# A change to a kernel

A Trainium2 kernel in raw Bass. Each change is traced through the code before it is run; then its result is given, and at the end why.

## The inputs

From the reference program:

~~~python
D_MODEL = 1024
BATCH = 1
SEQ = 1024
DEPTH = 1
N_META = 16
HEAD_DIM = 64
ATTN_HEADS = 8
ATTN_WIDTH = ATTN_HEADS * HEAD_DIM
CONV_WIDTH = D_MODEL - ATTN_WIDTH
CONV_GROUPS = CONV_WIDTH // HEAD_DIM
CONV_K = 3
BLOCK_Q = 128
N_EXPERT_GROUPS = 4
EXPERTS_PER_GROUP = 8
N_EXPERTS = N_EXPERT_GROUPS * EXPERTS_PER_GROUP
TOP_K = 2
D_EXPERT = 512
EXPERT_BLOCK = 128
EPS = 1e-6
MASK_VALUE = -1e30
SPLIT_SIZES = (ATTN_WIDTH, ATTN_WIDTH, ATTN_WIDTH, ATTN_HEADS, CONV_WIDTH, CONV_WIDTH, CONV_WIDTH)
PROJ_COLS = sum(SPLIT_SIZES)
SPLIT_POINTS = tuple(int(p) for p in np.cumsum(SPLIT_SIZES)[:-1])
kernel_name = "hymba_fox_shortconv_hiermoe_block"
_drawn_inputs = setup_inputs
def setup_inputs(seed: int = 0) -> dict:
    key = jax.random.key(seed)
    ks = jax.random.split(key, 20)
    def nrm(k, shape, scale):
        return jax.random.normal(k, shape, jnp.float32) * scale
    return {
        "x": nrm(ks[0], (BATCH, SEQ, D_MODEL), 1.0),
        "meta_tokens": nrm(ks[1], (N_META, D_MODEL), 1.0),
        "norm_mix_g": 1.0 + nrm(ks[2], (DEPTH, D_MODEL), 0.02),
        "w_in": nrm(ks[3], (DEPTH, D_MODEL, PROJ_COLS), D_MODEL ** -0.5),
        "b_forget": jax.random.uniform(ks[4], (DEPTH, ATTN_HEADS), jnp.float32, 1.0, 5.0),
        "q_norm_g": 1.0 + nrm(ks[5], (DEPTH, HEAD_DIM), 0.02),
        "k_norm_g": 1.0 + nrm(ks[6], (DEPTH, HEAD_DIM), 0.02),
        "conv_w": nrm(ks[7], (DEPTH, CONV_K, CONV_WIDTH), CONV_K ** -0.5),
        "attn_out_g": 1.0 + nrm(ks[8], (DEPTH, ATTN_WIDTH), 0.02),
        "conv_out_g": 1.0 + nrm(ks[9], (DEPTH, CONV_WIDTH), 0.02),
        "w_out": nrm(ks[10], (DEPTH, D_MODEL, D_MODEL), D_MODEL ** -0.5),
        "norm_ffn_g": 1.0 + nrm(ks[11], (DEPTH, D_MODEL), 0.02),
        "w_router_group": nrm(ks[12], (DEPTH, D_MODEL, N_EXPERT_GROUPS), D_MODEL ** -0.5),
        "b_router_group": nrm(ks[13], (DEPTH, N_EXPERT_GROUPS), 0.01),
        "w_router_expert": nrm(ks[14], (DEPTH, D_MODEL, N_EXPERTS), D_MODEL ** -0.5),
        "b_router_expert": nrm(ks[15], (DEPTH, N_EXPERTS), 0.01),
        "w_gate": nrm(ks[16], (DEPTH, N_EXPERTS, D_MODEL, D_EXPERT), D_MODEL ** -0.5),
        "w_up": nrm(ks[17], (DEPTH, N_EXPERTS, D_MODEL, D_EXPERT), D_MODEL ** -0.5),
        "w_down": nrm(ks[18], (DEPTH, N_EXPERTS, D_EXPERT, D_MODEL), D_EXPERT ** -0.5),
    }
def setup_inputs(seed=0):
    import zlib
    import numpy as np
    out = dict(_drawn_inputs(seed))
    spreads = {}
    factors = {'q_norm_g': 3.452,
     'k_norm_g': 3.147,
     'attn_out_g': 3.227,
     'conv_out_g': 3.105,
     'norm_ffn_g': 2.898,
     'b_router_group': 6.689,
     'b_router_expert': 5.342}
    for name, (base, spread) in spreads.items():
        noise = np.random.default_rng([zlib.crc32(name.encode()), seed]).standard_normal(out[name].shape)
        drawn = base * np.exp(spread * noise) if base else spread * noise
        out[name] = __import__('jax').numpy.asarray(drawn.astype(out[name].dtype))
    for name, factor in factors.items():
        out[name] = (out[name] * factor).astype(out[name].dtype)
    return out
~~~

## The kernel

This version passes the check below. Parts that the changes do not touch are left out, as marked.

~~~python
import concourse.bass as bass
from concourse import mybir
from contextlib import ExitStack
F32 = mybir.dt.float32
BF16 = mybir.dt.bfloat16
I32 = mybir.dt.int32
U32 = mybir.dt.uint32
F32R = mybir.dt.float32r
ALU = mybir.AluOpType
ACT = mybir.ActivationFunctionType
AX = mybir.AxisListType
P = 128
D = 1024
KT = D // P
T = 1024
NT = T // P
# ... lines 17 to 19 left out
HD = 64
AW = H * HD
# ... lines 22 to 27 left out
NE = 32
# ... lines 29 to 33 left out
MAX_OVER = 2 * T // P - 1
COLS = NE + MAX_OVER + 11
LAST = NE + MAX_OVER + 3
HALF = 64
FIXED = 2
NOWHERE = 1 << 20
WC = 8 + NE
STEPS = T // P
TABC = STEPS * NE
TABW = TABC + 8
DEAL, RUN = 16, P // 16
VC = AW // 2
CT_AT, V_FIRST = 3, 5
HH = H // 2
# ... lines 48 to 50 left out
BASE = 16512
class Plan:
    def __init__(self, nc, at, end):
        self.nc, self.at, self.end = nc, at, end
    def __call__(self, name, shape, dt=F32):
        n = 1
        for s in shape[1:]:
            n *= s
        size = n * (2 if dt == BF16 else 4)
        t = self.nc.alloc_sbuf_tensor_at(name, list(shape), dt, offset=self.at)
        self.at += -(-size // 32) * 32
        assert self.at <= self.end, (name, self.at, self.end)
        return t
# ... lines 64 to 77 left out
R7, R6 = NT - 1, NT - 2
# ... lines 79 to 134 left out
def build(nc, x, meta, g_mix, w_in, b_forget, gq, gk, conv_w, g_attn, g_conv, w_out, g_ffn,
          w_rg, b_rg, w_re, b_re, w_gate, w_up, w_down, out):
    ctx = ExitStack()
    with ctx:
        def sem(name):
            return ctx.enter_context(nc.semaphore(name))
        top = BASE + 212864
        small = Plan(nc, BASE, BASE + 24000)
# ... lines 143 to 178 left out
        gratio = small("gratio", [P, 1])
        gden = small("gden", [P, 1])
        rk2 = small("rk2", [P, 2, NE])
        rank = small("rank", [P, 2])
        over7 = small("over7", [P, 2, 7])
# ... lines 184 to 191 stand in the diff
        bexp = small("bexp", [P, COLS], I32)
        plan = small("plan", [P, 3], I32)
        idxg = small("idxg", [P, 2], I32)
        idxs = small("idxs", [P, 2], I32)
        A0 = small.at
# ... lines 197 to 201 left out
        p.at = x_at + 4 * KT * AW
        conv_at = p.at
        conv = p("conv", [P, CT, T])
        v_at = p.at
# ... lines 206 to 212 left out
        p.at = qT_at + 66560
# ... lines 214 to 262 left out
        zx = Plan(nc, conv_at, v_at)("zx", [P, NT, D // 2])
        Z0, K0, Q0, VB = CT + 1, CT + 3, CT + 5, CT + 6
        head_chunk = {("K", 0): K0, ("K", 1): K0 + 1, ("Q", 0): Q0, ("Q", 1): VB + 1}
        n_chunks = CT + 8
# ... lines 267 to 276 stand in the diff
        u2 = a_("u2", [P, D])
        u2Th = a_("u2Th", [P, KT, P], F32R)
        u2Tl = a_("u2Tl", [P, KT, P], F32R)
        gffn_b = a_("gffn_b", [P, D])
        woh = a_("woh", [P, CT, D], F32R)
        wol = a_("wol", [P, CT, D], F32R)
        probs = a_("probs", [P, 2, 2, KEYS])
        metas = a_("metas", [P, H, META])
        metamin = a_("metamin", [P, H])
        pT_odd = a_("pT_odd", [P, 2 * (NT + 1) * P])
        lgc = a_("lgc", [WC, P])
# ... lines 288 to 295 stand in the diff
        aT = Plan(nc, b_.at, v_at)("aT", [P, CT, P])
# ... lines 297 to 299 left out
        oc = Plan(nc, conv_at, v_at - 4 * 2 * D)
# ... lines 301 to 314 left out
        rowf = oc("rowf", [1, COLS])
        odd = oc("odd", [1, COLS // 2, 2])
        is_small = oc("is_small", [1, COLS])
# ... lines 318 to 320 left out
        w_ = Plan(nc, v_at, top)
        wg = w_("wg", [P, 2, KT, F])
        wu = w_("wu", [P, 2, KT, F])
        wd = w_("wd", [P, 2, FT, D])
        raw = {"g": wg, "u": wu, "d": wd}
# ... lines 326 to 332 stand in the diff
        xh2, xh1 = f_("xh_second", [P, KT, P], F32R), f_("xh_first", [P, KT, P], F32R)
        xl2, xl1 = f_("xl_second", [P, KT, P], F32R), f_("xl_first", [P, KT, P], F32R)
        xh, xl = [xh1, xh2], [xl1, xl2]
        ha = Plan(nc, f_.at, conv_at)("ha", [P, FT, HALF])
# ... lines 337 to 349 stand in the diff
        def buf(job, width, rows=P):
            at = 3 * 512 * side(job)
# ... lines 352 to 363 stand in the diff
        gmix_in = sem("gmix_in")
# ... lines 365 to 382 left out
        pool_step = sem("pool_step")
# ... lines 384 to 424 left out
        rows_out = sem("u2_rows_out")
        h1_out = sem("h1_rows_out")
# ... lines 427 to 429 left out
        slot_ready = sem("slot_ready")
# ... lines 431 to 436 stand in the diff
        routing_operands = sem("routing_operands_ready")
        gate_exp = sem("gate_exp")
# ... lines 439 to 441 left out
        xg_in = [sem("xg_in_0"), sem("xg_in_1")]
# ... lines 443 to 447 left out
        done_with = {m: [sem(f"done_with_{m}_{s}") for s in range(2)] for m in "gud"}
# ... lines 449 to 453 left out
        y_taken = sem("y_taken")
        ys_out = [sem("ys_out_0"), sem("ys_out_1")]
# ... lines 456 to 465 stand in the diff
            eng.wait_ge(used[side(job)], uses(job))
# ... lines 467 to 514 left out
        def _(sp):
            w_in_k = w_in.rearrange("(k p) c -> p k c", p=P)
            def load_x(n):
                t = toks[n]
                src = meta[:, :] if t == NT else x[P * t:P * (t + 1), :]
# ... lines 520 to 550 left out
            for i in range(NT):
# ... lines 552 to 558 left out
                if i == 0:
                    sp.wait_ge(wol_ready, CT)
                else:
                    sp.wait_ge(h1_out, 16 * i)
                    sp.wait_ge(u2_ready, i)
                sp.dma_start(h1b[:, :], dram_part[P * i:P * (i + 1), :]).then_inc(xr_in, 16)
            sp.wait_ge(pv_done, UNITS)
            for e in range(2):
                sp.dma_start(wg[:, e, :, :], w_gate[e].rearrange("(p k) f -> p k f", p=P)).then_inc(wg_in[e], 16)
                sp.dma_start(wu[:, e, :, :], w_up[e].rearrange("(p k) f -> p k f", p=P)).then_inc(wu_in[e], 16)
                if e:
                    wait_x_made(sp, ("L", NT - 1))
                sp.dma_start(wd[:, e, :, :], w_down[e].rearrange("(p k) f -> p k f", p=P)).then_inc(wd_in[e], 16)
            def load_matrix(m, e, b, s):
                src = {"g": w_gate, "u": w_up, "d": w_down}[m]
                sp.wait_ge(done_with[m][s], b // 2 + counted[m][s])
                sp.dma_start(raw[m][:, s, :, :], src[e].rearrange("o (p k) f -> p (o k) f", p=P)
                             ).then_inc(w_in_sems[m][s], 16)
            sp.wait_ge(route_ready, 1)
            sp.wait_ge(blocks_ready, 1)
# ... lines 579 to 592 left out
            load_matrix("g", second, last, 1)
# ... lines 594 to 609 stand in the diff
            def then(ins):
                count[0] += 1
                ins.then_inc(pool_step, 1)
                pool.wait_ge(pool_step, count[0])
            then(nc.gpsimd.memset(eps_b[:], EPS))
            then(nc.gpsimd.memset(ident[:], 0.0))
            nc.gpsimd.affine_select(out=ident[:], in_=ident[:], compare_op=ALU.not_equal, fill=1.0, base=0,
                                    pattern=[[-1, P]], channel_multiplier=1).then_inc(consts, 1)
# ... lines 618 to 621 left out
            then(nc.gpsimd.affine_select(out=maskf[:], in_=maskf[:], compare_op=ALU.is_ge, fill=NEG, base=0,
                                         pattern=[[-1, P]], channel_multiplier=1))
            then(nc.gpsimd.affine_select(out=sel[:].rearrange("h c (r d) -> h c r d", r=2),
                                         in_=sel[:].rearrange("h c (r d) -> h c r d", r=2),
                                         compare_op=ALU.not_equal, fill=1.0, base=0,
                                         pattern=[[-2, CT], [-1, 2], [0, HD]], channel_multiplier=1))
            then(nc.gpsimd.affine_select(out=tri[:], in_=tri[:], compare_op=ALU.is_ge, fill=0.0, base=0,
                                         pattern=[[1, P]], channel_multiplier=-1))
            then(nc.gpsimd.affine_select(out=tris[:], in_=tris[:], compare_op=ALU.is_gt, fill=0.0, base=0,
                                         pattern=[[1, P]], channel_multiplier=-1))
            for n in range(2):
                then(nc.gpsimd.memset(blockones[HD * n:HD * (n + 1), HD * n:HD * (n + 1)], 1.0 / HD))
            then(nc.gpsimd.iota(iota128[:], pattern=[[1, P]], base=0, channel_multiplier=0,
                                allow_small_or_imprecise_dtypes=True))
# ... lines 636 to 646 stand in the diff
            pool.dma_start(gattnT[:, :], g_attn.rearrange("(k p) -> p k", p=P), **slow).then_inc(params, 16)
# ... lines 648 to 654 left out
            pool.dma_start(br_b[:, 0:NG], b_rg.partition_broadcast(P)).then_inc(params, 16)
# ... lines 656 to 662 stand in the diff
                pool.dma_start(zx[:, ts, :], x_tiles[:, ts, cols]).then_inc(zx_in[part][n], 16)
# ... lines 664 to 678 left out
            for n in (1, 0):
# ... lines 680 to 686 left out
                for h in range(H // 2):
# ... lines 688 to 699 stand in the diff
            dealt_rows = dram_slots.rearrange("(c a k) n -> a c (k n)", c=RUN, a=DEAL)
            for i in range(NT):
                if 0 < i < NT - 1:
# ... lines 703 to 721 stand in the diff
            pool.wait_ge(pool_step, count[0])
            nc.gpsimd.iota(expert[:, :], pattern=[[0, 1]], base=0, channel_multiplier=1,
                           allow_small_or_imprecise_dtypes=True).then_inc(codes_ready, 1)
            nc.gpsimd.iota(codes[:, :], pattern=[[NE, STEPS]], base=-TABC, channel_multiplier=1,
                           allow_small_or_imprecise_dtypes=True).then_inc(codes_ready, 1)
            nc.gpsimd.iota(over_no[:, :], pattern=[[1, STEPS - 1]], base=0, channel_multiplier=0,
# ... lines 728 to 761 stand in the diff
                nc.gpsimd.tensor_copy(idxg[:, s:s + 1], column(b, bcol)).then_inc(idx_ready, 1)
                pool.wait_ge(idx_ready, n_idx)
                pool.sem_inc(pool_pass, 1)
# ... lines 765 to 780 stand in the diff
            gather(2, 0, 3)
            gather(3, 1, 4)
# ... lines 783 to 804 stand in the diff
            def start(job):
# ... lines 806 to 918 left out
            def extra(kind, i):
# ... lines 920 to 1140 left out
            pairs_from = pe.value_load(plan[0:1, 0:1], min_val=2, max_val=LAST)
# ... lines 1142 to 1174 left out
        def _(act):
            count = [0]
            A = nc.scalar.activation
            def then(ins):
                count[0] += 1
                ins.then_inc(act_step, 1)
                act.wait_ge(act_step, count[0])
# ... lines 1182 to 1219 left out
            act.wait_ge(consts, 2)
            act.wait_ge(params, 16 * NPAR)
            A(ones64[:, :], blockones[:, :], ACT.Copy).then_inc(exact_ready, 1)
            A(selr[:, :, :], sel[:, :, :], ACT.Copy).then_inc(exact_ready, 1)
            A(wrh[:, :, :], wr[:, :, :], ACT.Copy).then_inc(exact_ready, 1)
            act.wait_ge(consts, 2)
            def conv_root(c):
# ... lines 1227 to 1233 left out
                A(rsb[:, :], rsb[:, :], ACT.Exp, scale=-0.5).then_inc(rsb_ready, 1)
            for c in range(CT):
# ... lines 1236 to 1240 left out
                A(csb[:, :].rearrange("p (j n) -> p j n", j=3), ps[:, b0:b0 + 3, 0:(T + 2) // 3],
                  ACT.Copy).then_inc(used[side(job)], 1)
# ... lines 1243 to 1248 left out
            for n, t in enumerate(toks):
# ... lines 1250 to 1252 left out
                A(v[0:r, t, VC:], ps[0:r, b0, 0:AW - VC], ACT.Copy)
                A(fz[0:r, t, :], ps[0:r, b0, AW - VC:AW - VC + H], ACT.Copy).then_inc(used[side(job)], 1)
                if n == 1:
                    conv_root(CT - 1)
# ... lines 1257 to 1263 stand in the diff
            act.wait_ge(f_ready, 1)
            then(A(fe[:, :, :], fe[:, :, :], ACT.Exp, scale=-1.0))
            A(fe[:, :, :], fe[:, :, :], ACT.Ln, bias=one_b[:, :]).then_inc(fe_ready, 1)
            high_chunk(K0)
            def copy_values(t):
                job, r = ("V", t, 0), rows(t)
                wait_made(act, job)
                A(v[0:r, t, 0:VC], ps[0:r, 3 * side(job), 0:VC], ACT.Copy).then_inc(used[side(job)], 1)
            def copy_heads(n):
# ... lines 1273 to 1277 left out
                own = slice(HH // 2 * part, HH // 2 * (part + 1))
                dst = kT[:, own, slice(*u_cols(t))] if kind == "K" else qT[:, own, P * t:P * (t + 1)]
                A(dst, turned_heads(n).rearrange("p (h n) -> p h n", h=HH // 2)[:, :, 0:r],
                  ACT.Copy).then_inc(heads_out, 1)
            for n, job in enumerate(qk):
# ... lines 1283 to 1291 left out
                if n == CT_AT:
# ... lines 1293 to 1298 left out
                    A(ckT[:, META:].rearrange("p (b n) -> p b n", b=2), ps[0:H, b0:b0 + 2, :], ACT.Copy,
                      scale=-1.0).then_inc(ck_turned, 1)
                    A(ckT[:, 0:META], ps[0:H, b0 + 2, 0:META], ACT.Copy, scale=-1.0).then_inc(ck_turned, 1)
# ... lines 1302 to 1318 left out
            def exponentials(u, a):
                i, c = divmod(u, PAIRS)
                act.wait_ge(scores_taken, 2 * u + a + 1)
                own = probs[:, u % 2, a, 0:width(i)]
                A(own, own, ACT.Exp, bias=negmax[:, u % 2, a:a + 1], scale=-1.0,
                  accum_out=rowsum[:, i % 2, 2 * c + a:2 * c + a + 1]).then_inc(probs_ready, 1)
            def extra(kind, i):
                if kind == "ASQ":
                    act.wait_ge(o_taken, i + 1)
                    if i:
                        wait_x_made(act, ("M", i - 1))
                    then(A(asq[:, :], ot[:, :], ACT.Square))
                    A(asqh[:, :], asq[:, :], ACT.Copy).then_inc(asqh_ready, 1)
                elif kind == "ARS":
                    job = ("M", i)
                    wait_x_made(act, job)
                    if i:
                        act.wait_ge(aT_ready, i)
                    A(rsa[:, :], ps[:, x_bank(job), :], ACT.Ln).then_inc(x_used, 1)
                    wait_x_used(act, job)
                    A(rsa[:, :], rsa[:, :], ACT.Exp, scale=-0.5).then_inc(rsa_ready, 1)
                elif kind == "AH":
                    act.wait_ge(aT_ready, i + 1)
                    if i:
                        wait_x_made(act, ("W1", i - 1))
                    A(aTh[:, :, :], aT[:, :, :], ACT.Copy).then_inc(aTh_ready, 1)
                elif kind == "URS":
                    wait_x_used(act, ("W1", i))
                    then(A(u2sq[:, :], h1b[:, :], ACT.Square, accum_out=ms[:, 2:3]))
                    inv_root(ms[:, 2:3], ms[:, 2:3], 1.0 / D).then_inc(u2rs_ready, 1)
                elif kind == "GE":
                    act.wait_ge(gate_ask, i + 1)
                    A(gex[:, :], lgt[:, 0:NG], ACT.Exp, bias=ngm[:, 0:1], accum_out=gsum[:, :])
                    A(gratio[:, :], top8[:, 1, 1:2], ACT.Exp, bias=ngm[:, 1:2]).then_inc(gate_exp, 1)
                else:
                    job = (kind, i)
                    wait_x_made(act, job)
                    if i:
                        wait_x_made(act, ("L", i - 1))
                    ks = slice(KT // 2 * int(kind[1]), KT // 2 * (int(kind[1]) + 1))
                    A(u2Th[:, ks, :].rearrange("p k n -> p (k n)"), ps[:, x_bank(job), :],
                      ACT.Copy).then_inc(u2Th_ready, 1)
# ... lines 1361 to 1382 left out
            def high(m, b, s, after):
                act.wait_ge(w_in_sems[m][s], 16 * ((b - s) // 2 + 1))
                if after is not None:
                    t, n_done = after
                    act.wait_ge(done_with[m][t], n_done + counted[m][t])
                for n in range(2):
                    A(flat_half(wh[m][:, :, :], n), flat_half(raw_kf(m, s), n), ACT.Copy).then_inc(w_high[m], 1)
# ... lines 1390 to 1396 left out
            nc.scalar.sem_inc(done_with["d"][1], 1)
            nc.scalar.sem_inc(hid_turned, 1)
            nc.scalar.sem_inc(x_taken, 1)
            nc.scalar.sem_inc(h_taken, 1)
            def high_x(b, s):
                act.wait_ge(x_turned, b + 1)
                A(xh[s][:, :, :].rearrange("p k n -> p (k n)"), big[:, 0:D], ACT.Copy).then_inc(xh_ready, 1)
            def take_x(b):
                act.wait_ge(x_turned, b + 1)
                A(xa[:, :, :].rearrange("p k (a c) -> p (k a) c", a=DEAL),
                  big[:, 0:D].rearrange("p (k a c) -> p (k a) c", k=KT, a=DEAL)[:, :, 0:HALF // DEAL],
                  ACT.Copy).then_inc(x_taken, 1)
            def silu(b, s):
                act.wait_ge(done_with["g"][s], b // 2 + 1)
                act.wait_ge(hid_ready, b + 0)
                A(sil[:, :], ps[:, (2, 7)[s], :], ACT.Silu).then_inc(sil_ready, 1)
            def silu_half(b):
                act.wait_ge(done_with["g"][1], b // 2 + 1)
                act.wait_ge(hid_ready, b + 0)
                A(sil[HALF:, :], ps[0:HALF, 7, :], ACT.Silu).then_inc(sil_ready, 1)
            def high_hidden(b):
                act.wait_ge(hid_turned, b + 2)
                A(hh[:, :, :].rearrange("p k n -> p (k n)"), ps[:, 4, :], ACT.Copy).then_inc(hh_ready, 1)
            def take_hidden(b):
# ... lines 1421 to 1435 stand in the diff
            act.wait_ge(route_ready, 1)
# ... lines 1437 to 1447 stand in the diff
                silu(b + 1, 1)
                high("g", b + 2, 0, (1, b // 2 + 1))
                high_x(b + 2, 0)
# ... lines 1451 to 1460 stand in the diff
                high("g", b + 2, 0, (0, b // 2 + 1))
# ... lines 1462 to 1468 stand in the diff
                take_x(b + 3)
# ... lines 1470 to 1482 stand in the diff
            V = nc.vector
            def then(ins):
                count[0] += 1
                ins.then_inc(dve_step, 1)
                dve.wait_ge(dve_step, count[0])
# ... lines 1488 to 1514 left out
            dve.wait_ge(consts, 2)
# ... lines 1516 to 1579 left out
            for n, job in enumerate(qk):
# ... lines 1581 to 1587 left out
                dst = kn[0:r, n % 2, :, :]
# ... lines 1589 to 1591 left out
                src = ps[0:r, 3 * side(job), 0:AW // 2].rearrange("p (h d) -> p h d", h=HH)
# ... lines 1593 to 1602 left out
            def extra(kind, i):
# ... lines 1604 to 1633 left out
                elif kind in ("W0", "W1"):
# ... lines 1635 to 1637 left out
                    own = h1b[:, 512 * int(kind[1]):512 * (int(kind[1]) + 1)]
                    V.tensor_tensor(own, ps[:, x_bank(job), :], own, ALU.add).then_inc(x_used, 1)
# ... lines 1640 to 1646 stand in the diff
                elif kind in ("U0", "U1"):
# ... lines 1648 to 1660 left out
                elif kind == "LT":
# ... lines 1662 to 1665 left out
                    V.tensor_tensor(lgt[:, :], ps[:, x_bank(job), 0:WC], br_b[:, :], ALU.add).then_inc(x_used, 1)
                elif kind == "RT":
# ... lines 1668 to 1679 left out
                    V.tensor_tensor(prev[:, i + 1, :], prev[:, i, :], both[:, i, :], ALU.add).then_inc(both_ready, 1)
# ... lines 1681 to 1708 left out
                elif kind == "HOT":
# ... lines 1710 to 1712 left out
                    then(V.tensor_scalar(rank_hot[:, 0, :], dealt[:, :], rank[:, 0:1], None, ALU.is_equal))
                    V.tensor_scalar(rank_hot[:, 1, :], dealt[:, :], rank[:, 1:2], None,
                                    ALU.is_equal).then_inc(routing_operands, 1)
                elif kind == "FIRST":
# ... lines 1717 to 1724 stand in the diff
                                        ALU.add).then_inc(x_used, 1)
                    else:
                        V.tensor_tensor(idxg[:, :], ps[:, x_bank(job), 0:FIXED], first_sum[:, :],
                                        ALU.add).then_inc(idx_ready, 2)
                        dve.wait_ge(idx_ready, 2)
                        dve.sem_inc(x_used, 1)
                    wait_x_used(dve, job)
                elif kind == "S":
                    then(V.tensor_tensor(over7[:, :, :], bc(rank[:, :], [P, 2, 7]),
# ... lines 1734 to 1746 stand in the diff
                dve.wait_ge(ck_masked[c // 2], H // 2)
# ... lines 1748 to 1824 left out
            extra("FIRST", R7)
            big_one, small_one = kinds[:, 0:1], kinds[:, 1:2]
            then(V.tensor_scalar(valid[:, :], lim[0:NE, :], cnt[:, :], None, ALU.is_lt))
            then(V.tensor_reduce(kinds[:, 2:3], valid[:, :], AX.X, ALU.add))
# ... lines 1829 to 1834 stand in the diff
            wait_x_made(dve, job)
# ... lines 1836 to 1845 left out
            then(V.tensor_scalar(halves[:, :], halves[:, :], -2, None, ALU.bitwise_and))
            then(V.tensor_copy(from_pairs, halves[:, :]))
            then(V.tensor_scalar(from_pairs, from_pairs, float(FIXED), None, ALU.add))
            then(V.tensor_copy(plan[0:1, 0:1], from_pairs[0:1, :]))
# ... lines 1850 to 1856 stand in the diff
            then(V.scalar_tensor_tensor(m0, small_one, sums[:, 1:2], m0, ALU.mult, ALU.add))
            then(V.tensor_scalar(place_m[:, 1:], over_no[:, :], over_at, None, ALU.add))
            then(V.scalar_tensor_tensor(spare, in_pairs, float(-FIXED), from_pairs, ALU.add, ALU.add))
# ... lines 1860 to 1876 left out
            wait_x_made(dve, job)
# ... lines 1878 to 1887 stand in the diff
                dve.wait_ge(w_high[m], 2 * nth + n + 1)
# ... lines 1889 to 1892 left out
            def hidden(b, s):
                dve.wait_ge(sil_ready, b + 1)
                dve.wait_ge(done_with["u"][s], b // 2 + 1)
                dve.wait_ge(hid_turned, b + 1)
                V.tensor_tensor(hid[:, :], sil[:, :], ps[:, 3, :], ALU.mult).then_inc(hid_ready, 1)
            def hidden_half(b):
                dve.wait_ge(sil_ready, b + 1)
                dve.wait_ge(done_with["u"][1], b // 2 + 1)
                dve.wait_ge(hid_turned, b + 1)
                V.tensor_tensor(hid[HALF:, :], sil[HALF:, :], ps[HALF:, 7, :], ALU.mult).then_inc(hid_ready, 1)
# ... lines 1903 to 1908 left out
            pairs_from = dve.value_load(plan[0:1, 0:1], min_val=2, max_val=LAST)
# ... lines 1910 to 1929 left out
            with dve.Fori(pairs_from, last, 2) as b:
# ... lines 1931 to 1936 left out
                hidden(b + 2, 0)
# ... lines 1938 to 1949 stand in the diff
def kernel(**inputs):
# ... lines 1951 to 1966 left out
~~~

## The check

Each version is built for the chip and then run in the instruction-level simulator with its race detector on. The run must end, and the outputs must be finite and agree with the reference within bounds. A version can fail by a data race, a semaphore race, a deadlock, NaN or inf, wrong values, a read of memory that it has not written, or a refusal by the build. The simulator fills memory that was never written with NaN and refuses most reads of bytes that still belong to an earlier tile. The race detector takes semaphore waits and drains, with what follows from them, as order. Queue order serves between TensorE's matmuls and transposes, except in the row-tile case below; on another engine it does not order a compute instruction's write after an earlier compute instruction's read, whatever the distance. It also counts as data races, when nothing orders them, two engines on one PSUM bank and 32-partition quadrant, reads included; two matmuls from different row tiles of one tiling mode into one bank and quadrant; and two Pool instructions in which different Q7 cores both read or both write the same 16 partitions, the cores being counted from each operand's start partition. A wait on an engine's compute instruction covers its earlier compute instructions. Most reads of SBUF or PSUM bytes last written under another tensor's name are refused, padding included.

## Change 1, to the kernel above

~~~diff
--- before.py
+++ after.py
@@ -184,8 +184,7 @@
         lim = small("lim", [P, 7])
         jblk = small("jblk", [P, 2])
         sloti = small("sloti", [P, 2, NT], I32)
-        aux = small("aux", [P, 2, NT], I32)
-        gates = small("gates", [P, 2, NT])
+        aux = small("aux", [P, 2, NT, 2], I32)
         eps_b = small("eps_b", [P, 1])
         one_b = small("one_b", [P, 1])
         bcol = small("bcol", [P, COLS], I32)
@@ -267,10 +266,7 @@
         chunk_raw = [(raw_a, raw_b)[u % 2] for u in range(CT + 1)] + [raw_z] * 2 + [raw_c] * 5
         chunk_parts = ([conv_parts[u % 2] for u in range(CT + 1)] + [z_parts[1], z_parts[0]] +
                        k_parts + [q_parts, v_parts, q_parts])
-        tab = Plan(nc, conv_at - 8 * TABW, conv_at)("tab", [P, 2 * TABW], I32)
-        lists_at = conv_at - 8 * TABW - 4 * 64
-        o_ = Plan(nc, lists_at, conv_at)
-        scol = o_("scol", [1, COLS], I32)
+        blank = Plan(nc, conv_at - 4 * TABC, conv_at)("blank", [P, TABC], I32)
         a_ = Plan(nc, A0, conv_at)
         wo = Plan(nc, A0, conv_at)("wo", [P, CT, D])
         h1b = a_("h1b", [P, D])
@@ -288,8 +284,7 @@
         row_codes = a_("row_codes", [P, NT])
         first_code = a_("first_code", [P, 2, FIXED])
         first_sum = a_("first_sum", [P, FIXED])
-        first_rows = a_("first_rows", [P, FIXED], I32)
-        assert a_.at <= lists_at
+        first_rows = a_("first_rows", [P, FIXED, 2], I32)
         ckT = Plan(nc, conv_at, v_at)("ckT", [H, KEYS])
         b_ = Plan(nc, conv_at, v_at)
         pT = [b_("pT_even", [P, 2 * (NT + 1) * P]), pT_odd]
@@ -326,7 +321,7 @@
         wlow_ = Plan(nc, v_at, top)
         wl = {"g": wlow_("wg_low", [P, 2, KT, F], F32R), "u": wlow_("wu_low", [P, 2, KT, F], F32R),
               "d": wlow_("wd_low", [P, 2, KT, F], F32R)}
-        f_ = Plan(nc, A0, lists_at)
+        f_ = Plan(nc, A0, conv_at)
         sil = f_("sil", [P, F])
         hid = f_("hid", [P, F])
         xa = Plan(nc, f_.at, conv_at)("xa", [P, KT, HALF])
@@ -337,13 +332,12 @@
         hh = f_("hh", [P, FT, P], F32R)
         hl = f_("hl", [P, FT, P], F32R)
         wh = {m: f_(f"w{m}_high", [P, KT, F], F32R) for m in "dug"}
+        tab = f_("tab", [P, 4 * TABW], I32)
+        scol = f_("scol", [1, COLS], I32)
+        gate_col = f_("gate_col", [1, COLS + 1], I32)
         e_ = Plan(nc, v_at - 4 * (2 * 2 * D), v_at)
         yb = e_("yb", [P, 2, D])
         xg = e_("xg", [P, 2, D])
-        l_ = Plan(nc, v_at, top)
-        h1t = l_("h1t", [P, NT, D])
-        y0 = l_("y0", [P, NT, D])
-        y1 = l_("y1", [P, NT, D])
         ps = ctx.enter_context(nc.psum_tensor("ps", [P, 8, 512], F32))
         OB = 6
         big = ps[:, :, :].rearrange("p b n -> p (b n)")
@@ -352,12 +346,10 @@
             return big[0:rows, at:at + width]
         def turned_heads(n):
             return ps[:, 6 + n % 2, 0:2 * P]
-        dram_u2 = nc.dram_tensor("u2_rows", [2 * T, D], F32).ap()
+        dram_u2 = nc.dram_tensor("u2_rows", [T, D], F32).ap()
         dram_part = nc.dram_tensor("conv_part_rows", [T, D], F32).ap()
         dram_ck = nc.dram_tensor("minus_cum_gates", [H * KEYS], F32).ap()
-        dram_h1 = nc.dram_tensor("h1_rows", [T, D], F32).ap()
-        ys = nc.dram_tensor("expert_rows", [2 * T, D], F32).ap()
-        dram_slots = nc.dram_tensor("slot_table", [P * TABC, 1], I32).ap()
+        dram_slots = nc.dram_tensor("slot_table", [P * TABC, 2], I32).ap()
         made = [sem("ring_made_0"), sem("ring_made_1")]
         used = [sem("ring_used_0"), sem("ring_used_1")]
         consts = sem("consts")
@@ -431,6 +423,7 @@
         slots_clear = sem("slot_table_clear")
         slots_out = sem("slots_out")
         table_in = sem("table_in")
+        table_ready = sem("table_ready")
         blocks_ready = sem("block_columns_ready")
         codes_ready = sem("expert_codes_ready")
         first_rows_in = sem("first_rows_in")
@@ -456,10 +449,6 @@
         idx_ready = sem("idx_ready")
         pool_pass = sem("pool_pass")
         yb_free = sem("yb_free")
-        all_out = sem("all_expert_rows_out")
-        y_in = [sem(f"y_in_{t}") for t in range(NT)]
-        fin_ready = sem("fin_ready")
-        fin_out = sem("fin_out")
         def wait_made(eng, job):
             eng.wait_ge(made[side(job)], uses(job))
         def wait_used(eng, job):
@@ -594,16 +583,6 @@
             load_matrix("u", second, last, 1)
             load_matrix("d", first, last, 0)
             load_matrix("d", second, last, 1)
-            for s in range(2):
-                sp.wait_ge(done_with["g"][s], last // 2 + 1)
-            sp.wait_ge(h1_out, 16 * NT)
-            for t in range(NT):
-                sp.dma_start(h1t[:, t, :], dram_h1[P * t:P * (t + 1), :]).then_inc(y_in[t], 16)
-            sp.wait_ge(all_out, 1)
-            for t in range(NT):
-                for dst, src in ((y0, ys[P * t:P * (t + 1), :]),
-                                 (y1, ys[T + P * t:T + P * (t + 1), :])):
-                    sp.dma_start(dst[:, t, :], src).then_inc(y_in[t], 16)
         @block.gpsimd
         def _(pool):
             count = [0]
@@ -636,11 +615,11 @@
             then(nc.gpsimd.iota(iotag[:], pattern=[[1, NG], [0, EG]], base=0, channel_multiplier=0,
                                 allow_small_or_imprecise_dtypes=True))
             for k in range(2):
-                then(nc.gpsimd.iota(aux[:, k, :], pattern=[[P, NT]], base=T * k, channel_multiplier=1))
+                then(nc.gpsimd.iota(aux[:, k, :, 0], pattern=[[P, NT]], base=0, channel_multiplier=1))
             then(nc.gpsimd.iota(lim[:], pattern=[[P, 7]], base=P, channel_multiplier=0,
                                 allow_small_or_imprecise_dtypes=True))
             then(nc.gpsimd.memset(prev[:, 0, :], 0.0))
-            nc.gpsimd.memset(tab[:], NOWHERE).then_inc(consts, 1)
+            nc.gpsimd.memset(blank[:], NOWHERE).then_inc(consts, 1)
             slow = dict(allow_slow_non_contiguous=True)
             pool.dma_start(wr[:, :, 0:NG], w_rg.rearrange("(k p) c -> p k c", p=P), **slow).then_inc(params, 16)
             pool.dma_start(wr[:, :, WC - NE:], w_re.rearrange("(k p) c -> p k c", p=P), **slow).then_inc(params, 16)
@@ -656,7 +635,8 @@
             pool.dma_start(br_b[:, WC - NE:], b_re.partition_broadcast(P)).then_inc(params, 16)
             pool.wait_ge(consts, 2)
             slot_rows = dram_slots.rearrange("(p c) n -> p (c n)", p=P)
-            pool.dma_start(slot_rows, tab[:, 0:TABC]).then_inc(slots_clear, 16)
+            for n in range(2):
+                pool.dma_start(slot_rows[:, TABC * n:TABC * (n + 1)], blank[:, :]).then_inc(slots_clear, 16)
             x_tiles = x.rearrange("(t p) c -> p t c", p=P)
             def load_zx(part, n):
                 ts, cols = slice(NT // 2 * n, NT // 2 * (n + 1)), slice(D // 2 * part, D // 2 * (part + 1))
@@ -688,12 +668,12 @@
                     own = half_ck[:, h, META:].rearrange("p (t k) -> p t k", k=P)
                     nc.gpsimd.tensor_tensor(own, own, maskf[:, :].unsqueeze(1).broadcast_to([P, NT, P]),
                                             ALU.add).then_inc(ck_masked[n], 1)
-            pool.wait_ge(slots_clear, 16)
+            pool.wait_ge(slots_clear, 32)
             def place(i):
                 pool.wait_ge(slot_ready, i + 1)
                 for k in range(2):
                     nc.gpsimd.indirect_dma_start(
-                        out=dram_slots[:, :], in_=aux[:, k, i:i + 1], in_offset=None,
+                        out=dram_slots[:, :], in_=aux[:, k, i, :], in_offset=None,
                         out_offset=bass.IndirectOffsetOnAxis(ap=sloti[:, k, i:i + 1].bitcast(U32), axis=0),
                         bounds_check=last_slot, oob_is_err=False).then_inc(slots_out, 16)
             last_slot = pool.to_reg(P * TABC - 1)
@@ -703,19 +683,18 @@
                     place(i - 1)
                 elif i:
                     pool.wait_ge(slots_out, 16 * 2 * (NT - 2))
-                    pool.dma_start(first_rows[:, :], dealt_rows[:, :, 0:FIXED],
+                    pool.dma_start(first_rows[:, :, :].rearrange("p k n -> p (k n)"), dealt_rows[:, :, 0:2 * FIXED],
                                    allow_slow_non_contiguous=True).then_inc(first_rows_in, 16)
                     pool.wait_ge(pv_done, UNITS)
                     nc.gpsimd.iota(dealt[:, :].rearrange("p (a c) -> p a c", a=DEAL), pattern=[[1, DEAL], [DEAL, RUN]], base=0,
                                    channel_multiplier=0, allow_small_or_imprecise_dtypes=True).then_inc(codes_ready, 1)
                 wait_x_used(pool, ("W1", i))
-                pool.dma_start(dram_h1[P * i:P * (i + 1), :], h1b[:, :]).then_inc(h1_out, 16)
+                pool.dma_start(out[P * i:P * (i + 1), :], h1b[:, :]).then_inc(h1_out, 16)
                 if i == 1:
                     nc.gpsimd.iota(row_codes[:, :], pattern=[[P, NT]], base=-NOWHERE, channel_multiplier=1,
                                    allow_small_or_imprecise_dtypes=True).then_inc(codes_ready, 1)
                 pool.wait_ge(u2_ready, i + 1)
-                for k in range(2 if i < NT - 1 else 1):
-                    pool.dma_start(dram_u2[T * k + P * i:T * k + P * (i + 1), :], u2[:, :]).then_inc(rows_out, 16)
+                pool.dma_start(dram_u2[P * i:P * (i + 1), :], u2[:, :]).then_inc(rows_out, 16)
             place(R6)
             nc.gpsimd.memset(xg[:], 0.0).then_inc(pool_step, 1)
             count[0] += 1
@@ -728,34 +707,36 @@
                            allow_small_or_imprecise_dtypes=True).then_inc(codes_ready, 1)
             nc.gpsimd.iota(odd[:, :, :], pattern=[[0, COLS // 2], [1, 2]], base=0, channel_multiplier=0,
                            allow_small_or_imprecise_dtypes=True).then_inc(codes_ready, 1)
-            last_row = pool.to_reg(2 * T - 1)
             last_token = pool.to_reg(T - 1)
-            pool.wait_ge(rows_out, 32 * NT - 16)
+            pool.wait_ge(rows_out, 16 * NT)
             for s in range(2):
                 pool.wait_ge(idx_ready, s + 1)
                 nc.gpsimd.indirect_dma_start(
-                    out=xg[:, s, :], out_offset=None, in_=dram_u2[0:T, :],
+                    out=xg[:, s, :], out_offset=None, in_=dram_u2[:, :],
                     in_offset=bass.IndirectOffsetOnAxis(ap=idxg[:, s:s + 1].bitcast(U32), axis=0),
                     bounds_check=last_token, oob_is_err=False).then_inc(xg_in[s], 16)
                 pool.sem_inc(yb_free, 1)
             pool.sem_inc(yb_free, 1)
             place(NT - 1)
-            pool.dma_start(dram_u2[2 * T - P:, :], u2[:, :]).then_inc(rows_out, 16)
             pool.wait_ge(slots_out, 16 * 2 * NT)
-            nc.gpsimd.memset(tab[:, TABC:], NOWHERE).then_inc(pool_step, 1)
+            nc.gpsimd.memset(tab[:, 2 * TABC:], NOWHERE).then_inc(pool_step, 1)
             count[0] += 1
             pool.wait_ge(pool_step, count[0])
-            pool.dma_start(tab[:, 0:TABC], dealt_rows).then_inc(table_in, 16)
-            pool.dma_start(tab[0:HALF, TABW:TABW + TABC], dealt_rows[:, 0:HALF // DEAL, :]).then_inc(table_in, 16)
-            pool.wait_ge(table_in, 32)
-            pool.wait_ge(rows_out, 32 * NT)
+            pool.dma_start(tab[:, 0:2 * TABC], dealt_rows).then_inc(table_in, 16)
+            for n in range(2):
+                pool.dma_start(tab[HALF * n:HALF * (n + 1), 2 * TABW:2 * (TABW + TABC)],
+                               dealt_rows[:, 0:HALF // DEAL, :]).then_inc(table_in, 16)
+            pool.wait_ge(table_in, 48)
+            nc.gpsimd.memset(tab[HALF:, 2 * TABW::2], NOWHERE).then_inc(table_ready, 1)
+            pool.wait_ge(table_ready, 1)
+            pool.wait_ge(h1_out, 16 * NT)
             pool.wait_ge(route_ready, 1)
             pool.wait_ge(blocks_ready, 1)
             last = pool.value_load(plan[0:1, 2:3], min_val=4, max_val=LAST)
             def column(b, columns):
                 if isinstance(b, int) and b < FIXED:
-                    return tab[:, b:b + 1]
-                c = pool.value_load(columns[0:1, bass.ds(b, 1)], min_val=0, max_val=TABW + TABC)
+                    return tab[:, 2 * b:2 * b + 1]
+                c = pool.value_load(columns[0:1, bass.ds(b, 1)], min_val=0, max_val=2 * (TABW + TABC))
                 return tab[:, bass.ds(c, 1)]
             def gather(b, s, n_idx):
                 pool.wait_ge(x_turned, b - 1)
@@ -765,16 +746,16 @@
                 nc.gpsimd.indirect_dma_start(
                     out=xg[:, s, :], out_offset=None, in_=dram_u2[:, :],
                     in_offset=bass.IndirectOffsetOnAxis(ap=idxg[:, s:s + 1].bitcast(U32), axis=0),
-                    bounds_check=last_row, oob_is_err=False).then_inc(xg_in[s], 16)
+                    bounds_check=last_token, oob_is_err=False).then_inc(xg_in[s], 16)
             def scatter(b, s, n_idx):
                 nc.gpsimd.tensor_copy(idxs[:, s:s + 1], column(b, scol)).then_inc(idx_ready, 1)
                 pool.wait_ge(idx_ready, n_idx)
                 pool.wait_ge(y_taken, b + 2)
                 pool.sem_inc(pool_pass, 1)
                 nc.gpsimd.indirect_dma_start(
-                    out=ys[:, :], in_=yb[:, s, :], in_offset=None,
+                    out=out[:, :], in_=yb[:, s, :], in_offset=None,
                     out_offset=bass.IndirectOffsetOnAxis(ap=idxs[:, s:s + 1].bitcast(U32), axis=0),
-                    bounds_check=last_row, oob_is_err=False).then_inc(ys_out[s], 16)
+                    bounds_check=last_token, oob_is_err=False, compute_op=ALU.add).then_inc(ys_out[s], 16)
             def free_result(s, n):
                 pool.wait_ge(ys_out[s], 16 * n)
                 pool.sem_inc(yb_free, 1)
@@ -783,22 +764,22 @@
             gather(4, 0, 5)
             scatter(0, 0, 6)
             gather(5, 1, 7)
+            free_result(0, 1)
             scatter(1, 1, 8)
-            free_result(0, 1)
             with pool.Fori(2, last, 2) as i:
                 for s in range(2):
                     gather(i + s + 4, s, 2 * (i + s) + 5)
+                    free_result(1 - s, i // 2 + s)
                     scatter(i + s, s, 2 * (i + s) + 6)
-                    free_result(1 - s, i // 2 + s)
             for s in range(2):
-                scatter(last + s, s, 2 * last + 5 + s)
                 if s == 0:
                     free_result(1, last // 2)
+                else:
+                    pool.wait_ge(ys_out[0], 16 * (last // 2 + 1))
+                scatter(last + s, s, 2 * last + 5 + s)
             for s in range(2):
                 pool.wait_ge(ys_out[s], 16 * (last // 2 + 1))
                 pool.wait_ge(xg_in[s], 16 * (last // 2 + 2))
-            pool.wait_ge(h1_out, 16 * NT)
-            pool.sem_inc(all_out, 1)
         @block.tensor
         def _(pe):
             mm = nc.tensor.matmul
@@ -1257,7 +1238,7 @@
                 if n == 3:
                     act.wait_ge(chunk_low, 2 * (CT + 1))
                     act.wait_ge(conv_done, CT)
-                    act.wait_ge(slots_clear, 16)
+                    act.wait_ge(slots_clear, 32)
                     for c in range(CT):
                         A(conv_h[:, c, :], conv[:, c, :], ACT.Copy).then_inc(conv_h_ready, 1)
             high_chunk(Z0 + 1)
@@ -1421,15 +1402,19 @@
                 act.wait_ge(hid_turned, b + 2)
                 A(ha[:, :, :], ps[:, 4, :].rearrange("p (k n) -> p k n", k=FT)[:, :, HALF:],
                   ACT.Copy).then_inc(h_taken, 1)
-            def take_y(n_done, n_free, s):
+            def gate(b, half):
+                c = act.value_load(gate_col[0:1, bass.ds(b + 1, 1)], min_val=0, max_val=2 * (TABW + TABC))
+                own = slice(0, P) if half is None else slice(HALF * half, HALF * (half + 1))
+                return tab[own, 1:][:, bass.ds(c, 1)].bitcast(F32)
+            def take_y(b, n_done, n_free, s):
                 act.wait_ge(done_with["d"][s], n_done + counted["d"][s])
                 act.wait_ge(yb_free, n_free)
-                A(yb[:, s, :], big[:, 5 * 512:7 * 512], ACT.Copy).then_inc(y_taken, 1)
+                A(yb[:, s, :], big[:, 5 * 512:7 * 512], ACT.Copy, scale=gate(b, None)).then_inc(y_taken, 1)
             def take_y_half(b):
                 act.wait_ge(done_with["d"][1], b // 2 + 1 + counted["d"][1])
                 act.wait_ge(yb_free, b + 2)
-                then(A(yb[0:HALF, 1, 0:512], ps[0:HALF, 5, :], ACT.Copy))
-                A(yb[0:HALF, 1, 512:], ps[HALF:, 6, :], ACT.Copy).then_inc(y_taken, 1)
+                then(A(yb[0:HALF, 1, 0:512], ps[0:HALF, 5, :], ACT.Copy, scale=gate(b, 0)))
+                A(yb[0:HALF, 1, 512:], ps[HALF:, 6, :], ACT.Copy, scale=gate(b, 1)).then_inc(y_taken, 1)
             high_x(0, 0)
             act.wait_ge(done_with["g"][0], 1)
             A(sil[:, :], ps[:, 2, :], ACT.Silu).then_inc(sil_ready, 1)
@@ -1437,11 +1422,13 @@
             pairs_from = act.value_load(plan[0:1, 0:1], min_val=2, max_val=LAST)
             last = act.value_load(plan[0:1, 2:3], min_val=4, max_val=LAST)
             wait_x_used(act, ("PLACE", 0))
-            act.wait_ge(rows_out, 32 * NT)
+            act.wait_ge(rows_out, 16 * NT)
+            act.wait_ge(table_ready, 1)
+            act.wait_ge(blocks_ready, 1)
             with act.Fori(0, pairs_from, 2) as b:
                 high("g", b + 1, 1, (0, b // 2 + 1))
                 high_x(b + 1, 1)
-                take_y(b // 2, b + 1, 1)
+                take_y(b - 1, b // 2, b + 1, 1)
                 high("d", b, 0, (1, b // 2))
                 high("u", b + 1, 1, (0, b // 2 + 1))
                 high_hidden(b)
@@ -1451,10 +1438,10 @@
                 high("u", b + 2, 0, (1, b // 2 + 1))
                 high("d", b + 1, 1, (0, b // 2 + 1))
                 high_hidden(b + 1)
-                take_y(b // 2 + 1, b + 2, 0)
+                take_y(b, b // 2 + 1, b + 2, 0)
                 silu(b + 2, 0)
             take_x(pairs_from + 1)
-            take_y(pairs_from // 2, pairs_from + 1, 1)
+            take_y(pairs_from - 1, pairs_from // 2, pairs_from + 1, 1)
             high("d", pairs_from, 0, (1, pairs_from // 2))
             with act.Fori(pairs_from, last, 2) as b:
                 high_hidden(b)
@@ -1462,7 +1449,7 @@
                 silu_half(b + 1)
                 high_x(b + 2, 0)
                 high("u", b + 2, 0, (0, b // 2 + 1))
-                take_y(b // 2 + 1, b + 2, 0)
+                take_y(b, b // 2 + 1, b + 2, 0)
                 take_hidden(b + 1)
                 silu(b + 2, 0)
                 take_y_half(b + 1)
@@ -1470,13 +1457,9 @@
                 high("d", b + 2, 0, (0, b // 2 + 1))
             high_hidden(last)
             silu_half(last + 1)
-            take_y(last // 2 + 1, last + 2, 0)
+            take_y(last, last // 2 + 1, last + 2, 0)
             take_hidden(last + 1)
             take_y_half(last + 1)
-            for t in range(NT):
-                act.wait_ge(fin_ready, t + 1)
-                act.dma_start(out[P * t:P * (t + 1), :], h1t[:, t, :]).then_inc(fin_out, 16)
-            act.wait_ge(fin_out, 16 * NT)
         @block.vector
         def _(dve):
             count = [0]
@@ -1640,7 +1623,7 @@
                 elif kind == "U2":
                     dve.wait_ge(u2rs_ready, i + 1)
                     if i:
-                        dve.wait_ge(rows_out, 32 * i)
+                        dve.wait_ge(rows_out, 16 * i)
                         wait_x_made(dve, ("U1", i - 1))
                     V.scalar_tensor_tensor(u2[:, :], h1b[:, :], ms[:, 2:3], gffn_b[:, :], ALU.mult,
                                            ALU.mult).then_inc(u2_ready, 1)
@@ -1717,8 +1700,7 @@
                     job = ("FIRST", i)
                     if i == R6:
                         dve.wait_ge(first_rows_in, 16)
-                        then(V.tensor_scalar(first_rows[:, :], first_rows[:, :], NOWHERE + T - 1, None, ALU.bitwise_and))
-                        then(V.tensor_copy(first_sum[:, :], first_rows[:, :]))
+                        then(V.tensor_copy(first_sum[:, :], first_rows[:, :, 0]))
                     wait_x_made(dve, job)
                     if i == R6:
                         V.tensor_tensor(first_sum[:, :], ps[:, x_bank(job), 0:FIXED], first_sum[:, :],
@@ -1734,13 +1716,14 @@
                                          lim[:, :].unsqueeze(1).broadcast_to([P, 2, 7]), ALU.is_ge))
                     then(V.tensor_reduce(jblk[:, :], over7[:, :, :], AX.X, ALU.add))
                     then(V.scalar_tensor_tensor(rank[:, :], rank[:, :], float(TABC), expid[:, :, i], ALU.mult, ALU.add))
-                    V.scalar_tensor_tensor(sloti[:, :, i], jblk[:, :], float(NE - P * TABC), rank[:, :],
-                                           ALU.mult, ALU.add).then_inc(slot_ready, 1)
+                    then(V.scalar_tensor_tensor(sloti[:, :, i], jblk[:, :], float(NE - P * TABC), rank[:, :],
+                                                ALU.mult, ALU.add))
                 else:
                     dve.wait_ge(gate_exp, i + 1)
                     then(V.scalar_tensor_tensor(gden[:, :], gratio[:, :], 1.0, gsum[:, :], ALU.add, ALU.mult))
-                    then(V.reciprocal(gates[:, 0, i:i + 1], gden[:, :]))
-                    V.tensor_tensor(gates[:, 1, i:i + 1], gates[:, 0, i:i + 1], gratio[:, :], ALU.mult)
+                    first_gate, second_gate = (aux[:, k, i, 1:2].bitcast(F32) for k in range(2))
+                    then(V.reciprocal(first_gate, gden[:, :]))
+                    V.tensor_tensor(second_gate, first_gate, gratio[:, :], ALU.mult).then_inc(slot_ready, 1)
             def take_scores(u, a):
                 i, c = divmod(u, PAIRS)
                 dve.wait_ge(scores_made, 2 * u + a + 1)
@@ -1829,6 +1812,7 @@
             then(V.tensor_scalar(big_one, cnt[:, :], float(HALF), free_expert[:, :], ALU.is_gt, ALU.mult))
             V.tensor_tensor(small_one, free_expert[:, :], big_one, ALU.subtract).then_inc(routing_operands, 1)
             extra("S", R7)
+            extra("GT", R7)
             then(V.tensor_scalar(fixed_at[:, :], expert[:, :], float(FIXED), None, ALU.is_lt))
             then(V.tensor_tensor(fixed_at[:, :], fixed_at[:, :], expert[:, :], ALU.mult))
             job = ("KIND", 0)
@@ -1850,7 +1834,6 @@
             then(V.tensor_scalar(plan[0:1, 1:2], from_pairs[0:1, :], 0.5, None, ALU.mult))
             then(V.scalar_tensor_tensor(spare, in_pairs, 2.0, from_pairs, ALU.mult, ALU.add))
             V.tensor_scalar(plan[0:1, 2:3], spare[0:1, :], -2.0, None, ALU.add).then_inc(route_ready, 1)
-            extra("GT", R7)
             dve.wait_ge(h1_out, 16 * NT)
             m0 = place_m[:, 0:1]
             then(V.tensor_tensor(m0, big_one, sums[:, 0:1], ALU.mult))
@@ -1878,10 +1861,14 @@
             V.tensor_scalar(rowf[:, :], ps[0:1, x_bank(job), 0:COLS], float(TABC), None, ALU.add).then_inc(x_used, 1)
             wait_x_used(dve, job)
             then(V.tensor_copy(bcol[0:1, :], rowf[:, :]))
+            then(V.tensor_scalar(bexp[0:1, :], bcol[0:1, :], NE - 1, None, ALU.bitwise_and))
+            then(V.tensor_scalar(rowf[:, :], rowf[:, :], 2.0, None, ALU.mult))
+            then(V.tensor_copy(bcol[0:1, :], rowf[:, :]))
             then(V.scalar_tensor_tensor(is_small[:, :], iota128[0:1, 0:COLS], from_pairs[0:1, :],
                                         odd[:, :, :].rearrange("p n t -> p (n t)"), ALU.is_ge, ALU.mult))
-            then(V.scalar_tensor_tensor(scol[:, :], is_small[:, :], float(TABW), rowf[:, :], ALU.mult, ALU.add))
-            V.tensor_scalar(bexp[0:1, :], bcol[0:1, :], NE - 1, None, ALU.bitwise_and).then_inc(blocks_ready, 1)
+            then(V.scalar_tensor_tensor(scol[:, :], is_small[:, :], float(2 * TABW), rowf[:, :], ALU.mult, ALU.add))
+            V.memset(gate_col[0:1, 0:1], 0)
+            V.tensor_copy(gate_col[0:1, 1:], scol[0:1, :]).then_inc(blocks_ready, 1)
             dve.wait_ge(w_high["u"], 2)
             rest("u", 0, 1)
             def low_half(m, nth, s, n):
@@ -1938,12 +1925,6 @@
                 low("d", nth + 1, 0)
             low_hidden(last, last // 2 + half_from)
             hidden_half(last + 1)
-            for t in range(NT):
-                dve.wait_ge(y_in[t], 48)
-                then(V.scalar_tensor_tensor(h1t[:, t, :], y0[:, t, :], gates[:, 0, t:t + 1], h1t[:, t, :],
-                                            ALU.mult, ALU.add))
-                V.scalar_tensor_tensor(h1t[:, t, :], y1[:, t, :], gates[:, 1, t:t + 1], h1t[:, t, :],
-                                       ALU.mult, ALU.add).then_inc(fin_ready, 1)
 _ORDER = ["x", "meta_tokens", "norm_mix_g", "w_in", "b_forget", "q_norm_g", "k_norm_g", "conv_w", "attn_out_g",
           "conv_out_g", "w_out", "norm_ffn_g", "w_router_group", "b_router_group", "w_router_expert",
           "b_router_expert", "w_gate", "w_up", "w_down"]
~~~

### Trace

**Step 1, the hunks in order.**
- `gates` goes. `aux` becomes `[P, 2, NT, 2]`, holding token and gate bits.
- `tab` and `scol` leave `lists_at`. `blank`, `[P, TABC]`, lies at `conv_at - 4*TABC`.
- `first_rows` becomes `[P, 2, 2]` and an assert goes.
- `f_` ends at `conv_at` and gains `tab [P, 4*TABW]`, `scol` and `gate_col`. `h1t`, `y0`, `y1` go.
- `dram_u2` shrinks to T rows, slot rows become pairs, `dram_h1` and `ys` go.
- `table_ready` is new. `all_out`, `y_in`, `fin_ready`, `fin_out` go.
- SP's final loads go.
- Pool: iota without `T*k`, two clearing DMAs, pair scatters, h1 stored to `out`, one u2 store per tile, three table DMAs plus a strided memset, doubled column numbers, accumulating scatter, `free_result` moved before each scatter.
- ACT: `gate`, scaled `take_y`, new waits, final stores gone.
- DVE: `rows_out` counts, unmasked `first_rows`, `slot_ready` moved from S to GT, GT(R7) earlier, doubled `bcol`, `gate_col`, final sum gone.

**Step 2, space.** In `small`, old `aux` and `gates` took 64 + 64 bytes and new `aux` takes 128, so A0 stays. The `f_` list is sil and hid 4096, xh/xl 16384, hh/hl 4096, wh 49152: 73728 bytes. Then tab takes 4224, scol 256 and gate_col 256, ending at 78464. The `a_` list is 20480 to the end of gffn_b, 32768 for woh/wol, probs 16640, metas and metamin 544, pT_odd 9216, lgc 512, and four blocks of 32: 80288. The old assert put that at or below `conv_at - 2368`, so `conv_at - A0` is at least 82656. Both plans fit, and `first_rows` still pads to 32, so `a_` stays clear of `blank` at `conv_at - 1024`.

**Step 3, what do tab, scol and gate_col overlay?** Offsets 73728 to 78464 lie inside pT_odd, 70432 to 79648. PE reads pT_odd until the last PV. Pool executes `pool.wait_ge(pv_done, UNITS)` at i = 7, before its memset of tab. The DVE writes of scol come after FIRST(R7), HOT and the routing, which consume Pool's later iotas and the last attention rows. The exact `codes_ready` wait is left out, but the data chain passes the last PV.

**Step 4, clearing the slot table.** `blank` is 256 wide and `slot_rows` is 512 wide. Two DMAs cover 0:256 and 256:512, giving 32. Pool and ACT both wait for 32. `consts` still reaches 2. `blank` lies inside the bytes the old `tab` memset covered. What else occupies them early is left out.

**Step 5, is slot_ready too early or too late?** S(i) writes `sloti` under `then`, and GT(i) writes both gates and increments. For R7 the printed order is S then GT, and `place(7)` waits for 8. For i < 7 the order of S and GT lies in the left-out schedule. Were GT first, the scatter would race. The printed lines show neither. GT(R7) needs `gate_exp` 8, which the ACT extra GE gives without needing anything after this DVE point. The last wait covers the reciprocal, as an earlier DVE instruction.

**Step 6, the pair rows.** `aux[:, k, i, :]` is `[P, 2]` and scatters to rows of two. Tokens are P*t + p for both k, so the old mask is no longer needed. An empty row gives NOWHERE in both words. `dealt_rows` is a=16, c=8, 512 wide, and `0:4` holds two pairs, matching `first_rows` at 4 words. `first_rows[:, :, 0]` selects the tokens.

**Step 7, u2 rows.** Eight stores give 128 = 16*NT. U2(i) waits for 16*i, and the first gather and ACT wait for 128. ACT's first write of xh2, on u2's bytes, is in the loop after that wait. No second read of u2 remains.

**Step 8, contents of tab.** The memset covers 512:1056 and is awaited before the DMAs. These fill 0:512 on all partitions and 528:1040 on both halves, `table_in` 48. `memset(tab[HALF:, 2 * TABW::2], NOWHERE)` then hides the upper tokens but leaves the odd words, the gates. Counted from start partition 64, this memset uses other Q7 cores than the first one. The `pool_step` wait orders the pair, and `table_ready` is awaited before the column copies. Every readable word is written under `tab`.

**Step 9, column numbers.** `bexp` is computed from undoubled `bcol` under `then`, and `bcol` is rewritten afterwards. An unused block gives 0 + 256, doubled 512, a NOWHERE column. Small, it is 528 + 512 = 1040, equal to `max_val` and NOWHERE too; its gate word 1041 is inside 1056. `gate_col[0]` is 0 for the dummy `take_y(-1)`. Block b reads entry b+1, which is scol[b]. For b = 0 and 1, scol must hold 0 and 2; `fixed_at` puts experts 0 and 1 at those places, though the placing matmul's lines are partly left out. The 59 entries cover last+2. ACT waits for `blocks_ready` and `table_ready` before its loop. Neither Pool's table path nor DVE's path to there needs an ACT loop step in the printed lines.

**Step 10, the scaled copies.** The Trainium skill's ScalarE page gives scale as an immediate or a `[128,1]` per-partition operand. In `take_y_half` the second copy reads `ps[HALF:]` and its gate comes from partitions 64 to 127, rank order a*4+c as `take_x` makes it. Scale and input partitions agree. The gate bits pass through I32 DMAs and a bitcast only, never a conversion. NOWHERE as fp32 is a tiny finite number, so padding gives no NaN.

**Step 11, are accumulating scatters ordered?** The skill's DMA page warns that an accumulate loses a write landing in between, and that duplicates inside one DMA are lost. A token's two experts differ, so one block names it once. Order: scatter 0, wait ys_out[0] 16, scatter 1. At i=2: wait ys_out[1] 16, scatter 2, wait ys_out[0] 32, scatter 3. A middle trip i=4: ys_out[1] 32, scatter 4, ys_out[0] 48, scatter 5. Tail: ys_out[1] 16*(last/2), scatter last, ys_out[0] 16*(last/2+1), scatter last+1. All are serial. The h1 stores are covered by `pool.wait_ge(h1_out, 16 * NT)`. `idxs[:, s]` is rewritten only after its old scatter was awaited. The accumulate is issued from GpSimd, as that page requires.

**Step 12, yb_free.** It starts at 3, serving takes -1, 0 and 1. Take 2 needs 4, given after scatter 0. Each free now comes before the next scatter, so it is never later than before and needs only an issued scatter. `idx_ready` counts keep their order 6, 7, 8. Pool ends after both `ys_out` totals; the waits of the removed final stage are gone with its increments.

**Step 13, weighing.** No printed line leads to a failure. The riskiest new access is the accumulation into `out`, closed by `free_result(1 - s, i // 2 + s)` before each scatter and the `ys_out[0]` wait in the tail. Residual doubt lies in the left-out S/GT order, the early tenant of blank's bytes, and the dynamic bitcast as a scale. The forecast is a pass.

Verdict before the run: it passes the check (chance of passing: 77 in 100).

### Result

The version passed the check. It also gave the right result on a Trainium2 chip.

## Why change 1 passed

A near version read memory that it had not written, or went out of bounds:

~~~text
RuntimeError: Attempt to read data for sbuf tensor tab_gate_219 (id: 176) accessed memory that's potentially conflicting with
  - tab_218 (line 60, 
~~~

From that version to this one:

~~~diff
--- before.py
+++ after.py
@@ -333,6 +333,5 @@
         hl = f_("hl", [P, FT, P], F32R)
         wh = {m: f_(f"w{m}_high", [P, KT, F], F32R) for m in "dug"}
-        tab = Plan(nc, f_.at, conv_at)("tab", [P, 4 * TABW], I32)
-        tab_gate = f_("tab_gate", [P, 4 * TABW])
+        tab = f_("tab", [P, 4 * TABW], I32)
         scol = f_("scol", [1, COLS], I32)
         gate_col = f_("gate_col", [1, COLS + 1], I32)
@@ -425,4 +424,5 @@
         slots_out = sem("slots_out")
         table_in = sem("table_in")
+        table_ready = sem("table_ready")
         blocks_ready = sem("block_columns_ready")
         codes_ready = sem("expert_codes_ready")
@@ -728,4 +728,6 @@
                                dealt_rows[:, 0:HALF // DEAL, :]).then_inc(table_in, 16)
             pool.wait_ge(table_in, 48)
+            nc.gpsimd.memset(tab[HALF:, 2 * TABW::2], NOWHERE).then_inc(table_ready, 1)
+            pool.wait_ge(table_ready, 1)
             pool.wait_ge(h1_out, 16 * NT)
             pool.wait_ge(route_ready, 1)
@@ -1403,6 +1405,6 @@
             def gate(b, half):
                 c = act.value_load(gate_col[0:1, bass.ds(b + 1, 1)], min_val=0, max_val=2 * (TABW + TABC))
-                return tab_gate[slice(HALF * half, HALF * (half + 1)) if half is not None else slice(0, P), 1:][
-                    :, bass.ds(c, 1)]
+                own = slice(0, P) if half is None else slice(HALF * half, HALF * (half + 1))
+                return tab[own, 1:][:, bass.ds(c, 1)].bitcast(F32)
             def take_y(b, n_done, n_free, s):
                 act.wait_ge(done_with["d"][s], n_done + counted["d"][s])
@@ -1422,5 +1424,5 @@
             wait_x_used(act, ("PLACE", 0))
             act.wait_ge(rows_out, 16 * NT)
-            act.wait_ge(table_in, 48)
+            act.wait_ge(table_ready, 1)
             act.wait_ge(blocks_ready, 1)
             with act.Fori(0, pairs_from, 2) as b:
~~~

The gate and its token share one table row: even word token, odd word fp32 bits. The easiest break is ACT reading those bits. In the near version the table DMAs and memset wrote the bytes as `tab`, while `gate` returned a slice of `tab_gate`, a second tensor over them. Its message names exactly that: a read of `tab_gate_219` conflicting with `tab_218`. The rule comes from the check: most reads of SBUF or PSUM bytes last written under another tensor's name are refused. Here `return tab[own, 1:][:, bass.ds(c, 1)].bitcast(F32)` reads under the writer's name, and `tab` has its own room in `f_`. ACT waits for `table_ready`, which follows `table_in` 48.

The near version also lacked `memset(tab[HALF:, 2 * TABW::2], NOWHERE)`. By the printed lines the upper copy of the small columns would then keep real tokens, and `scatter` would add upper `yb` rows that `take_y_half` does not write. That consequence was not run.

The other risk is the read-modify-write into `out`. The DMA page says that another write landing in between is lost. `pool.wait_ge(h1_out, 16 * NT)`, `free_result(0, 1)` before scatter 1, `free_result(1 - s, i // 2 + s)` before each scatter of the loop, and the tail's `free_result(1, last // 2)` and `ys_out[0]` wait keep every write apart.

The trace in hindsight. Steps 8 and 11 decide it: "Every readable word is written under `tab`", and the scatters one at a time. Recounted: `f_` ends at 73728 + 4224 + 256 + 256 = 78464; `a_` at 80288, plus 2368 is 82656; the small column's limit is 528 + 512 = 1040, its gate word 1041 below 1056. Step 5's order of S and GT for i < 7 and its `gate_ask` path, step 4's early tenant of `blank`, and step 9's placing matmul rested on left-out lines. The pass settles the first three for the simulator, and the right values settle the placing. The dynamic bitcast as a scale, doubted in step 13, is accepted, and the chip run gave the right result.

To carry over. When integer and fp32 words are packed into one table, check that each reader takes its view from the tensor that was written, not from a second tensor at the same address. When scatters become accumulates into shared rows, check that each waits for the previous one's full semaphore count.
